# GELU-gated multiply: short first and last tiles, GELU in place in the input buffers, separate load and store semaphores

A Trainium2 kernel in Tile, reviewed for correctness before it was run.

## The reference

~~~python
import numpy as np
from scipy.special import erf
def setup_inputs():
    batch, seq, dim = (32, 512, 2048)
    return {'x': np.random.randn(batch, seq, dim).astype(np.float32)}
def reference(x: np.ndarray) -> np.ndarray:
    half_dim = x.shape[-1] // 2
    x1, x2 = (x[..., :half_dim].copy(), x[..., half_dim:].copy())
    gelu_x1 = 0.5 * x1 * (1 + erf(x1 / np.sqrt(2)))
    return (gelu_x1 * x2).astype(np.float32)
import numpy as _np_drawn
_drawn = setup_inputs
def setup_inputs():
    _np_drawn.random.seed(182683824)
    return _drawn()
~~~

## The kernel before

This version passed the check below.

~~~python
from contextlib import ExitStack
import concourse.bass as bass
import concourse.tile as tile
from concourse import bass_utils, mybir
from concourse._compat import with_exitstack
GELU = mybir.ActivationFunctionType.Gelu
@with_exitstack
def kernel_body(
    ctx: ExitStack,
    tc: tile.TileContext,
    x: bass.AP,
    out: bass.AP,
):
    nc = tc.nc
    P = nc.NUM_PARTITIONS
    x_flat = x.flatten_outer_dims()
    out_flat = out.flatten_outer_dims()
    n_rows, dim = x_flat.shape
    half = dim // 2
    R = 8
    x_t = x_flat.rearrange("(n p r) d -> n p r d", p=P, r=R)
    o_t = out_flat.rearrange("(n p r) d -> n p r d", p=P, r=R)
    n_tiles = x_t.shape[0]
    x_bufs = [nc.alloc_sbuf_tensor(f"x{k}_tile", [P, R, dim], x.dtype) for k in range(2)]
    o_bufs = [nc.alloc_sbuf_tensor(f"o{k}_tile", [P, R, half], out.dtype) for k in range(2)]
    first = [nc.alloc_semaphore(f"first{j}") for j in range(2)]
    ready = [nc.alloc_semaphore(f"ready{k}") for k in range(2)]
    gelu_done = nc.alloc_semaphore("gelu_done")
    mul_done = nc.alloc_semaphore("mul_done")
    tail_stored = nc.alloc_semaphore("tail_stored")
    opened = nc.alloc_semaphore("opened")
    scrap = nc.alloc_sbuf_tensor("scrap_tile", [8, 128], x.dtype)
    n = {sem.name: 0 for sem in [*first, *ready, gelu_done, mul_done, tail_stored, opened]}
    def out_tile(i):
        if i == n_tiles - 1:
            flat = x_bufs[(i - 1) % 2].rearrange("p r d -> p (r d)")
            return flat[:, : R * half].rearrange("p (r d) -> p r d", r=R)
        return o_bufs[i % 2]
    def counted(ins, sem, by):
        ins.then_inc(sem, by)
        n[sem.name] += by
    def load(i, rows, sem):
        ins = nc.sync.dma_start(out=x_bufs[i % 2][:, rows, :], in_=x_t[i][:, rows, :])
        counted(ins, sem, 16)
        return ins
    def store(queue, i, rows, sem):
        queue.wait_ge(mul_done, n[mul_done.name])
        counted(
            queue.dma_start(out=o_t[i][:, rows, :], in_=out_tile(i)[:, rows, :]), sem, 16
        )
    opening = nc.scalar.dma_start(out=scrap[:, :], in_=x_t[0][:8, 0, :128])
    counted(opening, opened, 16)
    for ins in (
        opening,
        load(0, slice(0, 4), first[0]),
        load(0, slice(4, 8), first[1]),
        load(1, slice(0, 8), ready[1]),
    ):
        tc.no_tile_sem_insts.add(ins.ins.name)
    tc.close()
    tc.compile()
    for i in range(n_tiles):
        k = i % 2
        last = i == n_tiles - 1
        pieces = i == 0
        steps = ((0, 2), (2, 4), (4, 8)) if pieces else ((0, 5), (5, 8))
        for lo, hi in steps:
            rows = slice(lo, hi)
            if i == 0 and lo % 4 == 0:
                nc.scalar.wait_ge(first[lo // 4], 16)
            elif lo == 0:
                nc.scalar.wait_ge(ready[k], n[ready[k].name])
                if last:
                    nc.scalar.wait_ge(mul_done, n[mul_done.name])
            counted(
                nc.scalar.activation(
                    out=out_tile(i)[:, rows, :], in_=x_bufs[k][:, rows, :half], func=GELU
                ),
                gelu_done,
                1,
            )
            nc.vector.wait_ge(gelu_done, n[gelu_done.name])
            counted(
                nc.vector.tensor_mul(
                    out=out_tile(i)[:, rows, :],
                    in0=out_tile(i)[:, rows, :],
                    in1=x_bufs[k][:, rows, half:],
                ),
                mul_done,
                1,
            )
            if pieces and hi % 4 == 0:
                store(nc.scalar, i, slice(hi - 4, hi), ready[k])
        if not pieces and i < n_tiles - 3:
            store(nc.scalar, i, slice(0, R), ready[k])
        if i + 2 < n_tiles:
            nc.sync.wait_ge(mul_done, n[mul_done.name])
            load(i + 2, slice(0, R), ready[k])
        if i >= n_tiles - 3:
            store(nc.sync, i, slice(0, R), tail_stored)
    nc.scalar.wait_ge(opened, 16)
    nc.scalar.drain()
    for sem in (*first, *ready, opened):
        nc.scalar.sem_clear(sem)
    nc.vector.drain()
    nc.vector.sem_clear(gelu_done)
    nc.sync.sem_clear(mul_done)
    nc.sync.wait_ge(tail_stored, n[tail_stored.name]).then_inc(
        tail_stored, -n[tail_stored.name]
    )
_INS = ['x']
_OUTS = [((32, 512, 1024), 'float32')]
def kernel(**inputs):
    import numpy as _np
    import concourse.bacc as _bacc
    import concourse.tile as _tile
    from concourse import mybir as _mybir
    from concourse.bass_utils import run_bass_kernel_spmd as _run
    nc = _bacc.Bacc("TRN2", target_bir_lowering=False, num_devices=1)
    arrays, args = {}, []
    for name in _INS:
        a = _np.ascontiguousarray(inputs[name])
        if a.dtype.kind in "iu":
            a = a.astype(_np.int64)
        arrays[f"in_{name}_dram"] = a
        args.append(nc.dram_tensor(f"in_{name}_dram", a.shape, _mybir.dt.from_np(a.dtype), kind="ExternalInput").ap())
    for i, (shape, dtype) in enumerate(_OUTS):
        dt = _mybir.dt.from_np(_np.dtype(dtype))
        args.append(nc.dram_tensor(f"out_{i}_dram", shape, dt, kind="ExternalOutput").ap())
    with _tile.TileContext(nc) as tc:
        kernel_body(tc, *args)
    r = _run(nc, [arrays], core_ids=[0])
    got = tuple(r.results[0][f"out_{i}_dram"] for i in range(len(_OUTS)))
    return got[0]
~~~

## The change

The kernel computes `gelu(x1) * x2` over 16384 rows. It uses a 4-row-deep tile at each end and 8-row tiles between, so the pipeline fills and empties sooner. GELU now writes back into the input buffer and only VectorE writes the output buffer, so ScalarE no longer has to wait for an old store before it starts a tile. The shared `ready` semaphores are split into `loaded`, awaited by ScalarE, and `stored`, awaited by VectorE. The last product goes into the idle input buffer, and the final stores are issued from the sync queue.

~~~diff
--- before.py
+++ after.py
@@ -16,95 +16,91 @@
     x_flat = x.flatten_outer_dims()
     out_flat = out.flatten_outer_dims()
     n_rows, dim = x_flat.shape
     half = dim // 2
-    R = 8
-    x_t = x_flat.rearrange("(n p r) d -> n p r d", p=P, r=R)
-    o_t = out_flat.rearrange("(n p r) d -> n p r d", p=P, r=R)
-    n_tiles = x_t.shape[0]
+    R, EDGE = 8, 4
+    bounds = [0, EDGE * P, *range((EDGE + R) * P, n_rows, R * P), n_rows]
+    n_tiles = len(bounds) - 1
+    depth = [(bounds[i + 1] - bounds[i]) // P for i in range(n_tiles)]
+    def tile_of(flat, i):
+        return flat[bounds[i] : bounds[i + 1], :].rearrange("(p r) d -> p r d", p=P)
     x_bufs = [nc.alloc_sbuf_tensor(f"x{k}_tile", [P, R, dim], x.dtype) for k in range(2)]
     o_bufs = [nc.alloc_sbuf_tensor(f"o{k}_tile", [P, R, half], out.dtype) for k in range(2)]
-    first = [nc.alloc_semaphore(f"first{j}") for j in range(2)]
-    ready = [nc.alloc_semaphore(f"ready{k}") for k in range(2)]
+    loaded = [nc.alloc_semaphore(f"loaded{k}") for k in range(2)]
+    stored = [nc.alloc_semaphore(f"stored{k}") for k in range(2)]
     gelu_done = nc.alloc_semaphore("gelu_done")
     mul_done = nc.alloc_semaphore("mul_done")
     tail_stored = nc.alloc_semaphore("tail_stored")
     opened = nc.alloc_semaphore("opened")
     scrap = nc.alloc_sbuf_tensor("scrap_tile", [8, 128], x.dtype)
-    n = {sem.name: 0 for sem in [*first, *ready, gelu_done, mul_done, tail_stored, opened]}
+    n = {
+        sem.name: 0
+        for sem in [*loaded, *stored, gelu_done, mul_done, tail_stored, opened]
+    }
+    def counted(ins, sem, by):
+        ins.then_inc(sem, by)
+        n[sem.name] += by
     def out_tile(i):
         if i == n_tiles - 1:
             flat = x_bufs[(i - 1) % 2].rearrange("p r d -> p (r d)")
             return flat[:, : R * half].rearrange("p (r d) -> p r d", r=R)
         return o_bufs[i % 2]
-    def counted(ins, sem, by):
-        ins.then_inc(sem, by)
-        n[sem.name] += by
-    def load(i, rows, sem):
-        ins = nc.sync.dma_start(out=x_bufs[i % 2][:, rows, :], in_=x_t[i][:, rows, :])
-        counted(ins, sem, 16)
+    def load(i):
+        ins = nc.sync.dma_start(out=x_bufs[i % 2][:, : depth[i], :], in_=tile_of(x_flat, i))
+        counted(ins, loaded[i % 2], 16)
         return ins
-    def store(queue, i, rows, sem):
+    def store(queue, i, lo, hi, sem):
         queue.wait_ge(mul_done, n[mul_done.name])
         counted(
-            queue.dma_start(out=o_t[i][:, rows, :], in_=out_tile(i)[:, rows, :]), sem, 16
+            queue.dma_start(out=tile_of(out_flat, i)[:, lo:hi, :], in_=out_tile(i)[:, lo:hi, :]),
+            sem,
+            16,
         )
-    opening = nc.scalar.dma_start(out=scrap[:, :], in_=x_t[0][:8, 0, :128])
+    opening = nc.scalar.dma_start(out=scrap[:, :], in_=x_flat[:8, :128])
     counted(opening, opened, 16)
-    for ins in (
-        opening,
-        load(0, slice(0, 4), first[0]),
-        load(0, slice(4, 8), first[1]),
-        load(1, slice(0, 8), ready[1]),
-    ):
+    for ins in (opening, load(0), load(1)):
         tc.no_tile_sem_insts.add(ins.ins.name)
     tc.close()
     tc.compile()
     for i in range(n_tiles):
         k = i % 2
         last = i == n_tiles - 1
-        pieces = i == 0
-        steps = ((0, 2), (2, 4), (4, 8)) if pieces else ((0, 5), (5, 8))
+        steps = ((0, 2), (2, 4)) if depth[i] == EDGE else ((0, 5), (5, 8))
+        products_before = n[mul_done.name]
         for lo, hi in steps:
-            rows = slice(lo, hi)
-            if i == 0 and lo % 4 == 0:
-                nc.scalar.wait_ge(first[lo // 4], 16)
-            elif lo == 0:
-                nc.scalar.wait_ge(ready[k], n[ready[k].name])
-                if last:
-                    nc.scalar.wait_ge(mul_done, n[mul_done.name])
-            counted(
-                nc.scalar.activation(
-                    out=out_tile(i)[:, rows, :], in_=x_bufs[k][:, rows, :half], func=GELU
-                ),
-                gelu_done,
-                1,
-            )
+            if lo == 0:
+                nc.scalar.wait_ge(loaded[k], n[loaded[k].name])
+            gelu = x_bufs[k][:, lo:hi, :half]
+            counted(nc.scalar.activation(out=gelu, in_=gelu, func=GELU), gelu_done, 1)
             nc.vector.wait_ge(gelu_done, n[gelu_done.name])
+            if lo == 0 and last:
+                nc.vector.wait_ge(mul_done, products_before)
+            elif lo == 0 and n[stored[k].name]:
+                nc.vector.wait_ge(stored[k], n[stored[k].name])
             counted(
                 nc.vector.tensor_mul(
-                    out=out_tile(i)[:, rows, :],
-                    in0=out_tile(i)[:, rows, :],
-                    in1=x_bufs[k][:, rows, half:],
+                    out=out_tile(i)[:, lo:hi, :], in0=gelu, in1=x_bufs[k][:, lo:hi, half:]
                 ),
                 mul_done,
                 1,
             )
-            if pieces and hi % 4 == 0:
-                store(nc.scalar, i, slice(hi - 4, hi), ready[k])
-        if not pieces and i < n_tiles - 3:
-            store(nc.scalar, i, slice(0, R), ready[k])
+            if i == 0:
+                store(nc.scalar, i, lo, hi, stored[k])
         if i + 2 < n_tiles:
             nc.sync.wait_ge(mul_done, n[mul_done.name])
-            load(i + 2, slice(0, R), ready[k])
-        if i >= n_tiles - 3:
-            store(nc.sync, i, slice(0, R), tail_stored)
+            load(i + 2)
+        if i >= n_tiles - 2:
+            store(nc.sync, i, 0, depth[i], tail_stored)
+        elif i > 0:
+            store(nc.scalar, i, 0, R, stored[k])
     nc.scalar.wait_ge(opened, 16)
     nc.scalar.drain()
-    for sem in (*first, *ready, opened):
+    nc.scalar.sem_clear(opened)
+    for sem in loaded:
         nc.scalar.sem_clear(sem)
     nc.vector.drain()
-    nc.vector.sem_clear(gelu_done)
+    for sem in (gelu_done, *stored):
+        nc.vector.sem_clear(sem)
     nc.sync.sem_clear(mul_done)
     nc.sync.wait_ge(tail_stored, n[tail_stored.name]).then_inc(
         tail_stored, -n[tail_stored.name]
     )
~~~

## The check

The check is the build for the chip, then a run in the instruction-level simulator with its race detector on. The run must end, and the outputs must be finite and agree with the reference within bounds. The ways it can end:

A. it passes
B. a data race: two accesses to the same memory (SBUF, PSUM or DRAM) that nothing orders, a PSUM bank conflict among them
C. a semaphore race: a wait that different increments can meet, or an increment or clear that is not ordered with a wait and can change what the wait sees
D. deadlock or hang: instructions wait on each other for ever, whether the build finds the cycle, the simulator stops, or the run times out
E. NaN or inf turns up in an output or on the way
F. wrong values: finite, but they differ from the reference by more than the check allows
G. a read of memory that was never written or still holds another tile's data, or an access out of bounds
H. the build refuses the kernel: no space, an operand or instruction that the hardware rules do not allow, or a check of the builder such as low-precision accumulation
I. the chip stops the program with an error

## The review, before the run

**Tiling.** `bounds` is 0, 512, then 1536 to 15872 in steps of 1024 (15 values), then 16384. That gives `n_tiles` = 17, with depth 4 for tiles 0 and 16 and depth 8 for tiles 1 to 15. The `steps` tuples cover 4 and 8 rows exactly. The row slices are disjoint and complete on both the DRAM input and the DRAM output.

**Space.** Two 64 KiB x buffers, two 32 KiB o buffers and the small scrap come to about 192.5 KiB per partition, as before. This is safe.

**x_bufs.** The sync queue writes them, ScalarE rewrites the first half in place, and VectorE reads both halves. Load to GELU is ordered by `nc.scalar.wait_ge(loaded[k], n[loaded[k].name])`. GELU to product is ordered by `gelu_done`. Reuse is ordered by `nc.sync.wait_ge(mul_done, ...)` before `load(i + 2)`; it covers GELU transitively, because VectorE waited for it first. Only one load per `loaded[k]` is in flight, so no wait can be met by the wrong increment.

**o_bufs.** VectorE writes them and store DMAs read them. From tile 2 on, `nc.vector.wait_ge(stored[k], n[stored[k].name])` demands the full total. Tile 0's two stores share `stored[0]`, but tile 2 waits for all 32. This is safe.

**Last tile's output.** `out_tile(16)` lies in `x_bufs[1]`, which held tile 15. VectorE waits for `mul_done` >= `products_before` = 32, so every product of tile 15 has finished, and so has its GELU. Tile 15's store reads `o_bufs[1]`, so nothing overlaps.

**Counts.** `gelu_done` and `mul_done` both reach 34. Sync waits for `mul_done` >= 34 before clearing it. ScalarE's last wait on it (30, for the store of tile 14) and VectorE's (32) both precede that point through the GELU and product chain. VectorE has waited for `gelu_done` >= 34. Both `loaded` totals are awaited at tiles 15 and 16 on the engine that clears them. `opened` is awaited, and `tail_stored` is awaited at 32.

**stored, the place of least trust.** `stored[1]` is raised by tiles 1, 3, ..., 13, and tile 15 waits for all of them. `stored[0]` is raised by tile 0 (32) and by tiles 2, 4, ..., 14 (seven times 16), 144 in total.

Tile 14 does not satisfy `if i >= n_tiles - 2` (15), so it takes `store(nc.scalar, i, 0, R, stored[k])`. The next tile of that parity is 16, the last one. There `if lo == 0 and last` is taken and the `elif` with the `stored[k]` wait is skipped. The highest wait on `stored[0]` is therefore 128, at tile 14 itself. The last 16 are awaited by no engine.

At the end `for sem in (gelu_done, *stored): nc.vector.sem_clear(sem)` clears that semaphore. `nc.vector.drain()` covers VectorE's own work, not a DMA issued from ScalarE. `nc.scalar.drain()` stands on another engine, and nothing carries its order to VectorE. The `tail_stored` wait covers only the stores of tiles 15 and 16. The Trainium skill's page on DMA says that completion is not FIFO per issuing engine and that only the full increment shows the data has landed, and the later stores here are issued from the sync queue, so they cannot stand in for this one.

So the clear and the last increment of `stored[0]` are unordered. A late increment would leave up to 16 in the semaphore, and the kernel also ends without awaiting tile 14's output. The old version sent its last three stores to `tail_stored`, and every `ready` total was awaited. Storing tile 14 to `tail_stored` from sync, or a `stored[0]` >= 144 wait before the clear, would close this.

**Data and numerics.** Tile 14's store reads `o_bufs[0]`, which nobody writes afterwards, so no data race follows. The in-place fp32 GELU and the product keep the same arithmetic. No unwritten rows are read, and no wait exceeds what earlier increments supply, so there is no deadlock.

Chances: A 9%, B 3%, C 83%, D 1%, E 0.5%, F 1%, G 1%, H 1%, I 0.5%.

Forecast: C

## The result

The version failed with a semaphore race.

~~~text
SemaphoreRace: DVE (I-293) clears semaphore 102:stored0 from 144 to 0 but is not ordered after these increments of it, which may then land after it:
  Activation (I-265) (incremented it to 144)
~~~

## The repair

A later version passed the same check. Against the failing version:

~~~diff
--- before.py
+++ after.py
@@ -91,7 +91,7 @@
         if i >= n_tiles - 2:
             store(nc.sync, i, 0, depth[i], tail_stored)
         elif i > 0:
-            store(nc.scalar, i, 0, R, stored[k])
+            store(nc.scalar, i, 0, R, tail_stored if i == n_tiles - 3 else stored[k])
     nc.scalar.wait_ge(opened, 16)
     nc.scalar.drain()
     nc.scalar.sem_clear(opened)
~~~

## Why

**The fault.** Four pieces of the changed code together leave one increment of `stored[0]` that no engine waits for.

1. `if i >= n_tiles - 2:` sends only the last two tiles' stores to `tail_stored`. There are 17 tiles, so these are tiles 15 and 16.
2. Tile 14 therefore falls to `store(nc.scalar, i, 0, R, stored[k])` with `k` = 0.
3. A store's increment on `stored[k]` is awaited first by the next tile of the same parity, at `nc.vector.wait_ge(stored[k], n[stored[k].name])`. For tile 14 that would be tile 16.
4. Tile 16 is the last tile. It takes `if lo == 0 and last:`, waits on `mul_done` instead, and skips the `elif`. Its product goes into an x buffer, so for the data it needs no wait on an o buffer.

**The arithmetic.** Tile 0 issues two stores and raises `stored[0]` by 32. Tiles 2, 4, 6, 8, 10 and 12 raise it by 16 each, to 128. Tile 14's wait, the last one on this semaphore, asks for that 128. Tile 14's own store then raises it to 144.

At the end VectorE runs `for sem in (gelu_done, *stored):` and clears it. The 128 is known to VectorE and the last 16 are not. This is the message: a clear "from 144 to 0", unordered after the increment by Activation that "incremented it to 144". I-265 is therefore tile 14's store, issued on the scalar queue.

Nothing else supplies the order. `nc.vector.drain()` stands on an engine that did not issue the DMA. Waiting for the load of tile 16 or for the `tail_stored` stores does not show that this one has landed: they are issued from the sync queue, and the Trainium skill's page on DMA says completion is not FIFO per issuing engine.

In the simulated run the increment had already landed when the clear ran, since the value was 144. The checker objects to the missing order and does not report a late arrival.

`stored[1]` is not named. Its increments come from tiles 1, 3, ..., 13, total 112, and tile 15 waits for all of them because it is not last.

**The repair.** Its only changed line is `store(nc.scalar, i, 0, R, tail_stored if i == n_tiles - 3 else stored[k])`. Tile 14's store stays on the scalar queue but counts on `tail_stored`.

`stored[0]` now ends at 128, the very value VectorE awaited before clearing it. `tail_stored` now totals 48 from tiles 14, 15 and 16. The existing `nc.sync.wait_ge(tail_stored, n[tail_stored.name])` takes the new total from the count `n`, and the same instruction subtracts it. The stores come from two queues, which does no harm, because the only wait is for the full total.

This is a cure and does more than silence the check: the increment is now awaited before its semaphore is reset, and the kernel awaits tile 14's output. The in-place GELU, the short end tiles and the `loaded` split are untouched by the repair, and the repaired version passed with them.

A `stored[0]` wait for 144 on VectorE before the clear should also work (not run).

**Not settled.** This message is all that is shown of the run; the outputs of the failing version are not shown. How late the store could really be is not shown either.

## On a chip

It can do harm: increments that land after the clear leave `stored[0]` above 0, and the DMA page of the Trainium skill says a DMA semaphore must be 0 at first use; a later run could then pass a `stored[0]` wait too early and overwrite an o buffer that is still being stored. This rests on that page and the code. Nothing shown tells how often the store is that late, or whether anything resets the semaphore or waits for the DMA between runs.

## The review in hindsight

The forecast was right, and the review named the semaphore, the store and the clear. The step that decided it was to total every increment of `stored[0]` to 144 and set that against the highest wait: "The highest wait on `stored[0]` is therefore 128, at tile 14 itself. The last 16 are awaited by no engine." Both numbers fit the tool's message.

It also closed the two tempting ways out, the drain on VectorE and the later stores on `tail_stored`, and kept the case apart from a data race by checking that nobody writes `o_bufs[0]` after tile 14.

One of its suggested fixes moved the store to the sync queue. The repair shows the move is unnecessary, since changing the semaphore alone was enough.

## What to carry to other kernels

When a change splits a semaphore or alters which stores count on it, write down for each semaphore the total of its increments and the highest wait on the clearing engine before the clear; the two must be equal, or something else must order the rest. Check the last trips first: if the final tile takes a different buffer and skips the usual wait, the store that last used the skipped buffer (here two trips earlier) may lose its only waiter. A drain on an engine that did not issue the DMA, or the completion of a later DMA on another queue, does not stand in for waiting on a DMA's own full increment.
